# A change to a kernel

A Trainium2 kernel in raw Bass. Each change is traced through the code before it is run; then its result is given, and at the end why.

## The inputs

From the reference program:

~~~python
D_MODEL = 1024
BATCH = 1
SEQ = 256
DEPTH = 2
CHUNK = 64
HEAD_DIM = 64
N_MIXERS = 4
HEADS_PER_GROUP = 4
GROUP_W = HEADS_PER_GROUP * HEAD_DIM
D_MIX = N_MIXERS * GROUP_W
Q_BLOCK = 128
SWA_KV_HEADS = 2
SWA_WINDOW_CHUNKS = 2
KV_W_SWA = SWA_KV_HEADS * HEAD_DIM
CHUNK_LEFT = 8
REL_CLIP = 128
ALIBI_MAX_BIAS = 8.0
D_FF_DENSE = 2816
N_EXPERTS = 8
TOP_K = 2
D_FF_EXPERT = 3584
RMS_EPS = 1e-6
COL_SIZES = (GROUP_W, GROUP_W, GROUP_W,
             GROUP_W, KV_W_SWA, KV_W_SWA,
             GROUP_W, GROUP_W, GROUP_W,
             GROUP_W, GROUP_W, GROUP_W, HEADS_PER_GROUP)
IN_COLS = sum(COL_SIZES)
kernel_name = "hybrid_chunk_causal_parallel_heads_moe"
_drawn_inputs = setup_inputs
def setup_inputs(seed: int = 0) -> dict:
    key = jax.random.key(seed)
    ks = jax.random.split(key, 20)
    n_dense = (DEPTH + 1) // 2
    n_moe = DEPTH // 2
    nrm = jax.random.normal
    f32 = jnp.float32
    return {
        "x": nrm(ks[0], (BATCH, SEQ, D_MODEL), f32),
        "g_mix": 1.0 + 0.02 * nrm(ks[1], (DEPTH, D_MODEL), f32),
        "w_in": nrm(ks[2], (DEPTH, D_MODEL, IN_COLS), f32) * D_MODEL ** -0.5,
        "b_f": jnp.linspace(2.0, 6.0, HEADS_PER_GROUP, dtype=f32)[None, :] + 0.1 * nrm(ks[3], (DEPTH, HEADS_PER_GROUP), f32),
        "g_q": 1.0 + 0.02 * nrm(ks[4], (DEPTH, 3, HEAD_DIM), f32),
        "g_k": 1.0 + 0.02 * nrm(ks[5], (DEPTH, 3, HEAD_DIM), f32),
        "swa_sinks": 0.5 * nrm(ks[6], (DEPTH, HEADS_PER_GROUP), f32),
        "rel_bias": 0.5 * nrm(ks[7], (DEPTH, HEADS_PER_GROUP, 2 * REL_CLIP + 1), f32),
        "g_out": 1.0 + 0.02 * nrm(ks[8], (DEPTH, N_MIXERS, GROUP_W), f32),
        "w_out": nrm(ks[9], (DEPTH, D_MIX, D_MODEL), f32) * D_MIX ** -0.5,
        "g_ffn": 1.0 + 0.02 * nrm(ks[10], (DEPTH, D_MODEL), f32),
        "w_ff_gate": nrm(ks[11], (n_dense, D_MODEL, D_FF_DENSE), f32) * D_MODEL ** -0.5,
        "w_ff_up": nrm(ks[12], (n_dense, D_MODEL, D_FF_DENSE), f32) * D_MODEL ** -0.5,
        "w_ff_down": nrm(ks[13], (n_dense, D_FF_DENSE, D_MODEL), f32) * D_FF_DENSE ** -0.5,
        "w_router": nrm(ks[14], (n_moe, D_MODEL, N_EXPERTS), f32) * D_MODEL ** -0.5,
        "w_exp_gate": nrm(ks[15], (n_moe, N_EXPERTS, D_MODEL, D_FF_EXPERT), f32) * D_MODEL ** -0.5,
        "w_exp_up": nrm(ks[16], (n_moe, N_EXPERTS, D_MODEL, D_FF_EXPERT), f32) * D_MODEL ** -0.5,
        "w_exp_down": nrm(ks[17], (n_moe, N_EXPERTS, D_FF_EXPERT, D_MODEL), f32) * D_FF_EXPERT ** -0.5,
    }
def setup_inputs(seed=0):
    import zlib
    import numpy as np
    out = dict(_drawn_inputs(seed))
    spreads = {}
    factors = {'g_q': 2.763, 'swa_sinks': 4.963}
    for name, (base, spread) in spreads.items():
        noise = np.random.default_rng([zlib.crc32(name.encode()), seed]).standard_normal(out[name].shape)
        drawn = base * np.exp(spread * noise) if base else spread * noise
        out[name] = __import__('jax').numpy.asarray(drawn.astype(out[name].dtype))
    for name, factor in factors.items():
        out[name] = (out[name] * factor).astype(out[name].dtype)
    return out
~~~

## The kernel

This version passes the check below. Parts that the changes do not touch are left out, as marked.

~~~python
from contextlib import ExitStack
import numpy as np
import concourse.bass as bass
from concourse import mybir
ALU = mybir.AluOpType
ACT = mybir.ActivationFunctionType
AX = mybir.AxisListType
F32 = mybir.dt.float32
F32R = mybir.dt.float32r
I32 = mybir.dt.int32
ds = bass.ds
P = 128
T = 256
NT = T // P
D = 1024
KD = D // P
L = 2
H = 4
# ... lines 19 to 23 left out
FD = 2816
FE = 3584
E = 8
# ... lines 27 to 29 left out
SC = 3 * P
# ... lines 31 to 37 left out
WIN = [{}, {}]
_at = 0
for _g in ORDER:
    WIN[0][_g] = _at
    _at += KD * COLS[_g]
WIN[1]["D"] = 2 * UNIT
WIN[1]["A"] = WIN[1]["D"] + KD * COLS["D"]
WIN[1]["C"] = 0
WIN[1]["B"] = 8 * UNIT
HANKEL = [_at, WIN[1]["A"] + KD * COLS["A"]]
# ... lines 48 to 51 left out
FT = 512
# ... lines 53 to 74 left out
C_ID, C_UP, C_NEGLOW = 0, 128, 128 + 257
C_AMASK = C_NEGLOW + 256
C_ANEG, C_CAUSAL, C_BLOCK = C_AMASK + SC, C_AMASK + 2 * SC, C_AMASK + 3 * SC
C_ALIBI = C_AMASK + 4 * SC
C_IOTA = C_ALIBI + H * SC
C_REV = C_IOTA + P
C_TOK = C_REV + E
C_ALL = C_TOK + NT
G_MIX, G_FFN, G_OUT, G_Q, G_K = 0, L * KD, 2 * L * KD, 3 * L * KD, 3 * L * KD + 3 * L
# ... lines 84 to 86 left out
R_DIFF, R_MASK, R_ALL = 14, 15, 25
def shape_constants():
# ... lines 89 to 104 left out
    c[:, C_IOTA:C_IOTA + P] = np.arange(P)[None]
# ... lines 106 to 108 left out
def trunk(nc, x_in, g_mix, w_in, b_f, g_q, g_k, swa_sinks, rel_bias, g_out, w_out, g_ffn,
          w_ff_gate, w_ff_up, w_ff_down, w_router, w_exp_gate, w_exp_up, w_exp_down, consts, out):
    with ExitStack() as ctx:
# ... lines 112 to 127 left out
        hT, hT_r = sb_both("hT", [P, KD, T])
        con = sb("con", [P, C_ALL])
# ... lines 130 to 148 left out
        wr = sb("wr", [P, KD, E])
# ... lines 150 to 175 left out
        mask = sb("mask", [P, NT, E])
        gates = sb("gates", [P, NT, E])
        slot = sb("slot", [P, NT, E])
# ... lines 179 to 188 left out
        ps = ctx.enter_context(nc.psum_tensor("ps", [P, 8, 512], F32))
        def scratch(l, n, size=H * SC):
            at = WIN[l]["D"] + n * H * SC
            return wmem[:, at:at + size]
        assert 4 * H * SC <= KD * COLS["D"]
# ... lines 194 to 196 left out
        assert all(5 * UNIT <= at and at + H * T <= 6 * UNIT for at in HANKEL)
# ... lines 198 to 203 left out
        def slots(a, part):
            return a[:, part * KD * P:(part + 1) * KD * P].rearrange("p (k t) -> p k t", t=P)
# ... lines 206 to 211 left out
        sel = osf[:, 0:T].rearrange("p (a t) -> p a t", t=P)
        selg = osf[:, T:2 * T].rearrange("p (a t) -> p a t", t=P)
        back = con[:, C_ALIBI:C_ALIBI + T]
        rows = con[:, C_ALIBI + T:C_ALIBI + T + D]
        ye = con[:, C_AMASK:C_AMASK + D]
# ... lines 217 to 219 left out
        def win(l, g):
            return wmem[:, WIN[l][g]:WIN[l][g] + KD * COLS[g]].rearrange("p (k c) -> p k c", k=KD)
        def unit(u, k=KD, cols=FT):
            return wmem[:, u * UNIT:u * UNIT + k * cols].rearrange("p (k c) -> p k c", k=k)
        wo = wmem[:, 6 * UNIT:8 * UNIT].rearrange("p (k c) -> p k c", k=KD)
# ... lines 225 to 233 left out
        s_raw = [[sem(f"set_{i}_{kind}_loaded") for kind in ("gate", "up", "down")] for i in range(2)]
        hi_ready = [sem(f"high_{kind}_ready") for kind in ("gate", "up", "down")]
        lo_ready = [sem(f"low_{kind}_ready") for kind in ("gate", "up", "down")]
# ... lines 237 to 287 left out
        r_pe = sem("router_pe_step")
        r_dve = sem("router_dve_step")
        r_act = sem("router_act_step")
        sel_ready = sem("selection_ready")
        gx_full = sem("gather_done")
        gx_dve = sem("gather_low_ready")
        gx_act = sem("gather_high_ready")
# ... lines 295 to 316 left out
        DENSE_STEPS = FD // FT + 1
        EXPERT_STEPS = FE // FT
        assert FD == (DENSE_STEPS - 1) * FT + FT // 2 and DENSE_STEPS % 2 == 0 and EXPERT_STEPS % 2 == 1
        MOE_STEPS = E * EXPERT_STEPS
        def steps(eng, one, n, first, use, parity):
            peeled = n if n == DENSE_STEPS else n - 4
            for s in range(peeled):
                one(s, (parity + s) % 2, first + s, use + (parity + s) // 2, None)
            if peeled == n:
                return
            with eng.Fori(0, 2) as i:
                for s in (peeled, peeled + 1):
                    one(s, (parity + s) % 2, eng.snap(i * 2 + (first + s)), eng.snap(i + (use + (parity + s) // 2)), i)
        def pairs(eng, body):
            with eng.Fori(0, E // 2) as pair:
                for p in range(2):
                    body(pair, p, eng.snap(pair * 2 + p), eng.snap(pair * (2 * EXPERT_STEPS) + (DENSE_STEPS + p * EXPERT_STEPS)),
                         eng.snap(pair * EXPERT_STEPS + (DENSE_STEPS // 2 + p * (EXPERT_STEPS // 2))))
# ... lines 335 to 352 left out
        def next_expert(eng, pair, p, run):
            if p == 0:
                run()
                return
            with eng.If(pair < E // 2 - 1):
                run()
            eng.end_ifs()
        def hidden_cols(s, dense):
            return FT // 2 if dense and s == 1 else FT
        def weight(u, kind, cols):
            k, c = (KD, cols) if kind < 2 else (cols // P, D)
            return units_r[u][:, 0:k * c].rearrange("p (k c) -> p k c", k=k)
        def quarter_r(u, q, cols):
            n = KD * cols // QUARTERS
            return units_r[u][:, q * n:(q + 1) * n]
        def quarter(u, q, cols):
            n = KD * cols // QUARTERS
            return wmem[:, u * UNIT + q * n:u * UNIT + (q + 1) * n]
        def scale_qk(eng, l, gi, g, t):
# ... lines 372 to 378 left out
            for b0, b1, s in ((0, 2, sq_), (2, nb, sk_)):
                dst = qkT[:, gi % 2, b0:b1, t * P:(t + 1) * P]
                src = bank((g, "qk", t))[:, b0 * P:b1 * P].rearrange("p (b c) -> p b c", c=P)
                if t == 0:
                    ins = eng.tensor_scalar(dst, src, s, None, ALU.mult)
                else:
                    ins = eng.activation(dst, src, ACT.Copy, scale=s)
            ins.then_inc(tr_free[FILL[g, "qk", t] % 2], 1)
# ... lines 387 to 390 left out
        def _(sp):
# ... lines 392 to 394 left out
            def load_w_in_d(l):
                for k0, k1, c0, c1, done in ((0, 4, 0, 2 * GW, s_win["D"]), (4, KD, 0, 2 * GW, s_wd[0]),
                                             (0, KD, 2 * GW, COLS["D"], s_wd[1])):
# ... lines 398 to 403 left out
            def load_up(w, l, i, kind, f0, cols=FT):
                sp.dma_start(unit(SETS[l][i][kind], KD, cols), w[:, ds(f0, cols)].rearrange("(k p) c -> p k c", p=P)) \
# ... lines 406 to 414 left out
            sp.dma_start(con[:, 0:P], consts[:, 0:P]).then_inc(s_id, 16)
# ... lines 416 to 424 left out
            sp.dma_start(con[:, P:C_ALL], consts[:, P:C_ALL]).then_inc(s_con, 16)
# ... lines 426 to 436 left out
            def first_steps(l, gate, up, down, second):
                cols = FT
                if l == 0:
                    load_up(gate, 0, 0, 0, 0, cols)
                sp.wait_ge(pr_full, l * NPF + PUNIT["A", 3] + 1)
                if l:
                    load_up(gate, 1, 0, 0, 0, cols)
                    sp.wait_ge(s_tabm, l + 1)
                    load_up(up, 1, 0, 1, 0, cols)
                sp.wait_ge(pr_full, l * NPF + PUNIT["C", 3] + 1)
                if l == 0:
                    load_up(up, 0, 0, 1, 0, cols)
                load_down(down, l, 0, 0, cols)
                sp.wait_ge(sc_full, l * NSU + SUSE["out"] + 1)
                load_up(gate, l, 1, 0, cols, second)
                load_up(up, l, 1, 1, cols, second)
# ... lines 453 to 463 left out
            for s in range(2, DENSE_STEPS):
                step(0, s % 2, (0, 1, 2), dense, s * FT - FT // 2, s)
            for done in (g_full, u_full, d_full):
                sp.wait_ge(done, 2 * (DENSE_STEPS - 1))
            load_w_in_d(1)
            load_w_in(1, "B")
            sp.wait_ge(g_full, 2 * DENSE_STEPS)
            sp.wait_ge(u_full, 2 * DENSE_STEPS)
# ... lines 472 to 474 left out
            sp.wait_ge(d_full, 2 * DENSE_STEPS)
# ... lines 476 to 478 left out
            for m in range(2, MOE_STEPS + 1):
                for kind, n in ((0, m), (1, m), (2, m - 1)):
                    if n == MOE_STEPS:
                        continue
                    e, s = divmod(n, EXPERT_STEPS)
                    step_ = DENSE_STEPS + n
# ... lines 485 to 494 left out
        def _(pe):
            ident = con[:, C_ID:C_ID + P]
            up = con[:, C_UP:C_UP + 257]
            neglow = con[:, C_NEGLOW:C_NEGLOW + 256]
# ... lines 499 to 512 left out
            def project(l, g, u):
# ... lines 514 to 524 left out
                for k in range(KD):
                    if u == 0 and g == "D" and k == 4:
                        pe.wait_ge(s_wd[0], 16 * (l + 1))
                    mm = pe.matmul(pbank(m)[:, 0:cols], hT[:, k, t * P:(t + 1) * P], win(l, g)[:, k, c0:c0 + cols],
                                   start=(k == 0), stop=(k == KD - 1))
# ... lines 530 to 545 left out
            def wait_scores_free(l, use):
                n = SUSE[use]
                if n:
                    pe.wait_ge(sc_free, l * NSU + n)
            def forget_sums(l):
# ... lines 551 to 554 left out
                for h in range(H):
                    pe.matmul(ps[:, 2 + h, 0:T], spbs[l][:, h, :], up[:, 1:1 + T], start=True, stop=False)
                    mm = pe.matmul(ps[:, 2 + h, P:T], spbs[l][:, H + h, :], up[:, 1:1 + P], start=False, stop=True)
                mm.then_inc(sc_full, 1)
            def scores(l, gi, g):
# ... lines 560 to 562 left out
                for h in range(H):
                    q, k = q_k(gi, g, h)
                    if g == "A":
                        pe.matmul(ps[:, 2 + h, 0:T], k[:, 0:P], q[:, 0:T], start=True, stop=True, skip_group_check=True)
                        mm = pe.matmul(ps[:, 2 + h, T:SC], k[:, P:T], q[:, P:T], start=False, stop=True,
                                       skip_group_check=True)
# ... lines 569 to 572 left out
            def stick_sums(l):
                pe.wait_ge(a_sp, 2 * (l + 1))
                pe.wait_ge(sc_free, l * NSU + SUSE["Aw"])
                for h in range(H):
                    o, sp_ = ps[:, 2 + h, :], L2s[l][:, h, :]
                    pe.matmul(o[:, 0:T], neglow[:, P:2 * P], sp_[:, 0:T], start=False, stop=True, skip_group_check=True)
                    pe.matmul(o[:, P:T], neglow[:, 0:P], sp_[:, T:SC], start=False, stop=True, skip_group_check=True)
                    mm = pe.matmul(o[:, T:SC], neglow[:, P:2 * P], sp_[:, T:SC], start=False, stop=True,
                                   skip_group_check=True)
# ... lines 582 to 684 left out
            def second_norm(l):
                norm(l, "y", (2, 3))
            def second_ready(l):
                emptied(pe, l, ("y", 2))
                emptied(pe, l, ("y", 3))
            def gate_up(l, i, step, bufs, src, t, cols, count, kinds=(0, 1)):
                for kind in kinds:
# ... lines 692 to 694 left out
                    for k in range(KD):
# ... lines 696 to 700 left out
                        mm = pe.matmul(o, xlk, hi[:, k, :], start=False, stop=(k == KD - 1))
# ... lines 702 to 707 left out
            def down(l, i, step, bufs, t, cols, done, count, first=False):
# ... lines 709 to 711 left out
                for b in range(blocks):
                    hhb, hlb = [a[:, bufs, b * P:(b + 1) * P] for a in (hh_r, hl_r)]
                    for half in range(2):
# ... lines 715 to 718 left out
                        pe.matmul(o, hhb, hi[:, b, c], start=(first and b == 0), stop=False, skip_group_check=True)
                        pe.matmul(o, hhb, lo[:, b, c], start=False, stop=False, skip_group_check=True)
                        mm = pe.matmul(o, hlb, hi[:, b, c], start=False, stop=(b == blocks - 1), skip_group_check=True)
                mm.then_inc(d_full, count)
            def all_tokens(l, n, first_step, use, parity):
                src = (xh_r, hT_r)
                def one(s, i, step, use_, _):
                    cols = hidden_cols(s, l == 0)
                    if l == 0 and s == 0:
                        gate_up(l, i, step, 0, src, 0, cols, 1, (0,))
                        second_norm(l)
                        gate_up(l, i, step, 0, src, 0, cols, 1, (1,))
                        second_ready(l)
# ... lines 732 to 738 left out
                    if s:
                        down(l, 1 - i, step - 1, 1, 1, hidden_cols(s - 1, l == 0), step * 2, 1, first=(s == 1))
                    transposes(0, cols, step * 2 + 1, 1)
                    gate_up(l, i, step, 1, src, 1, cols, 1)
                    down(l, i, step, 0, 0, cols, step * 2 + 1, 1, first=(s == 0))
                    transposes(1, cols, step * 2 + 2, 1)
                steps(pe, one, n, first_step, use, parity)
                down(l, (parity + n - 1) % 2, first_step + (n - 1), 1, 1, FT, first_step * 2 + 2 * n, 1)
            pe.wait_ge(s_id, 16)
            pe.wait_ge(s_gain, 16 * 7)
            pe.transpose(ps[:, 0, 0:G_ALL], grow, con[0:G_ALL, C_ID:C_ID + G_ALL]).then_inc(gains_T, 1)
# ... lines 750 to 770 stand in the diff
                    for b in range(4):
                        for t in range(NT):
                            mm = pe.matmul(ps[:, 4 + half, b * P:(b + 1) * P], xs[:, t, (4 * half + b) * P:(4 * half + b + 1) * P],
                                           sel[:, t, :], start=(t == 0), stop=(t == NT - 1))
                    mm.then_inc(gx_full, 1)
            def index(e):
                pe.wait_ge(sel_ready, e + 1)
                for t in range(NT):
                    mm = pe.matmul(ps[:, 4, 0:1], sel[:, t, :], con[:, C_TOK + t:C_TOK + t + 1], start=(t == 0),
                                   stop=(t == NT - 1))
                mm.then_inc(idx_full, 1)
            def row_transposes(e):
                pe.wait_ge(s_rows, 16 * e)
                for half in range(2):
                    for b in range(4):
                        k = 4 * half + b
                        mm = pe.transpose(ps[:, 4 + half, b * P:(b + 1) * P], rows[:, k * P:(k + 1) * P], ident)
                    mm.then_inc(gx_full, 1)
            def back_transposes(e):
                pe.wait_ge(gx_dve, e * KD + KD)
                for t in range(NT):
                    mm = pe.transpose(ps[:, 4, t * P:(t + 1) * P], selg[:, t, :], ident)
                mm.then_inc(back_full, 1)
            def half_up(m, kind):
# ... lines 795 to 803 stand in the diff
                    pe.matmul(o, xhk, hi[:, k, :], start=(k == 0), stop=False)
                    pe.matmul(o, xhk, lo[:, k, :], start=False, stop=False)
                    mm = pe.matmul(o, xlk, hi[:, k, :], start=False, stop=(k == KD - 1))
                mm.then_inc((g_full, u_full)[kind], 2)
            def scatter(e, t):
                pe.wait_ge(ye_dve, e + 1)
                pe.wait_ge(ye_act, e + 1)
                pe.wait_ge(gx_back, 1)
                if t:
                    pe.wait_ge(x_added, e * 4 + 6)
                for half in range(2):
                    pe.matmul(ps[:, 4 + half, :], back[:, t * P:(t + 1) * P], ye[:, half * 512:(half + 1) * 512],
                              start=True, stop=True).then_inc(e_full, 1)
            def slot_down(m):
                e, s = divmod(m, EXPERT_STEPS)
                step = DENSE_STEPS + m
                if s == 0 and e:
                    pe.wait_ge(ye_dve, e)
                    pe.wait_ge(ye_act, e)
                if m == 0:
# ... lines 824 to 830 stand in the diff
                    if e + 1 < E and s == 2:
                        index(e + 1)
                    if m == 1:
                        transposes(0, FT, DENSE_STEPS * 2 + 2, 2)
                    half_up(m, 1)
                    if m:
                        slot_down(m - 1)
                        transposes(m % 2, FT, (DENSE_STEPS + m) * 2 + 2, 2)
                    if e + 1 < E and s == 4:
                        row_transposes(e + 1)
                    if e + 2 == E and s == 5:
                        back_transposes(E - 1)
                slot_down(MOE_STEPS - 1)
                for t in range(NT):
# ... lines 845 to 854 stand in the diff
            def norm(l, name):
                y = name == "y"
                parts = y and l == 0
                def read(i):
                    t = i // 2
                    filled(act, l, (name, i))
                    for b in range(4):
                        k = 4 * (i % 2) + b
                        c = (G_FFN if y else G_MIX) + l * KD + k
                        ins = act.activation((xh_r if parts else hT)[:, k, t * P:(t + 1) * P],
                                             bank((name, i))[:, b * P:(b + 1) * P], ACT.Copy, scale=gT[:, c:c + 1])
                    ins.then_inc(xh_ready if parts else tr_free[1], 1)
# ... lines 867 to 908 left out
            def softmax(l, gi, g):
                act.wait_ge(m_ready, 3 * l + SOFT.index(g) + 1)
                for h in range(H):
                    for t in range(NT):
                        c0, c1 = (0, P) if t == 0 else (P, SC)
                        n = t * H + h
                        ins = act.activation(Lbufs[l][:, h, c0:c1], Lbufs[l][:, h, c0:c1], ACT.Exp, bias=nm[:, n:n + 1],
                                             accum_out=rsum[:, n:n + 1])
                    ins.then_inc(p_ready, 1)
# ... lines 918 to 934 left out
            def read_oT(l, g):
                filled(act, l, (g, "oT"))
                for kk in range(2):
                    k = 2 * CAT[g] + kk
                    c = G_OUT + l * 8 + k
                    ins = act.activation(oT[:, :, k * P:(k + 1) * P],
                                         bank((g, "oT"))[:, kk * T:(kk + 1) * T].rearrange("p (a c) -> p a c", a=NT),
                                         ACT.Copy, scale=gT[:, c:c + 1])
                ins.then_inc(tr_free[FILL[g, "oT"] % 2], 1)
# ... lines 944 to 976 left out
            def high(l, i, kind, step, use, cols=FT, first=False):
                act.wait_ge(s_raw[i][kind], (use + 1) * 16)
                if not first:
                    act.wait_ge((g_full, u_full, d_full)[kind], step * 2)
                for q in range(QUARTERS):
                    act.activation(quarter_r(HIGH[l][kind], q, cols), quarter(SETS[l][i][kind], q, cols),
                                   ACT.Copy).then_inc(hi_ready[kind], 1)
            def first_high(l):
                act.wait_ge(pr_full, l * NPF + PUNIT["B", 1] + 1)
                act.wait_ge(s_tabm, l + 1)
                for kind in range(2 - l):
                    high(l, 0, kind, l * DENSE_STEPS, l * (DENSE_STEPS // 2), hidden_cols(0, l == 0), first=True)
# ... lines 989 to 994 left out
            def all_tokens(l, n, first_step, use, parity):
                def one(s, i, step, use_, loop):
                    cols = hidden_cols(s, l == 0)
                    silu(0, step * 2 + 1, 1, cols)
                    high(l, i, 2, step, use_, cols, first=(s == 0 and l == 0))
                    hidden_high(0, step * 2 + 1, 1, cols)
                    after = hidden_cols(s + 1, l == 0)
                    unless_last(act, s, n, loop, lambda: high(l, 1 - i, 0, step + 1, use_ + i, after))
                    silu(1, step * 2 + 2, 1, cols)
                    unless_last(act, s, n, loop, lambda: high(l, 1 - i, 1, step + 1, use_ + i, after))
                    hidden_high(1, step * 2 + 2, 1, cols)
                steps(act, one, n, first_step, use, parity)
            attention(0)
            all_tokens(0, DENSE_STEPS, 0, 0, 0)
# ... lines 1009 to 1015 stand in the diff
                        act.wait_ge(gx_full, e * 2 + (k // 4 + 1))
                    c = G_FFN + KD + k
                    act.activation(xeh_r[e % 2][:, k, :], ps[:, 4 + k // 4, (k % 4) * P:(k % 4 + 1) * P], ACT.Copy,
                                   scale=gT[:, c:c + 1]).then_inc(gx_act, 1)
            def read_back():
                act.wait_ge(back_full, 1)
                act.activation(back, ps[:, 4, 0:T], ACT.Copy).then_inc(gx_back, 1)
            def read_out(e):
                act.wait_ge(d_full, (DENSE_STEPS + (e + 1) * EXPERT_STEPS) * 2)
                if e:
# ... lines 1026 to 1033 stand in the diff
                    silu(i, step * 2 + 2, 2, FT)
                    if m + 1 < MOE_STEPS:
                        for kind in range(2):
                            high(1, 1 - i, kind, step + 1, (step + 1) // 2)
                    if s == 0 and e:
                        read_out(e - 1)
                    hidden_high(i, step * 2 + 2, 2, FT)
                    high(1, i, 2, step, step // 2)
                    if e + 1 < E and s == 4:
                        gather_high(e + 1)
                    if e + 2 == E and s == 5:
# ... lines 1045 to 1058 stand in the diff
            pool.memset(picked[:], 0)
            pool.memset(spot[:], 0)
            pool.memset(mhalf[:], -0.5).then_inc(rx_part, 1)
            done = [1]
            def rstd(mean, total, scale, out_, part, ready, value):
                pool.tensor_scalar(mean, total, scale, EPS, ALU.mult, ALU.add).then_inc(part, 1)
                pool.wait_ge(part, value)
                n = mean.shape[-1]
                pool.tensor_tensor(out_, mean, mhalf[:, 0:n], ALU.pow).then_inc(ready, 1)
            def norm(l, name):
                n = 2 * l + (name == "y")
# ... lines 1070 to 1083 left out
            def extend():
                pool.wait_ge(s_rel, 16)
                pool.tensor_copy(ext_rows[:, RB - 1:EXT], ext_rows[:, RB - 2:RB - 1].broadcast_to([L * H, EXT - RB + 1])) \
# ... lines 1087 to 1092 left out
            for l in range(L):
# ... lines 1094 to 1096 left out
                for gi, g in enumerate(ORDER + [None]):
# ... lines 1098 to 1103 left out
                    if gi == 1:
# ... lines 1105 to 1109 left out
                        for h in range(H):
                            for c0, c1 in ((0, P), (P, SC)):
# ... lines 1112 to 1114 left out
                                ins = pool.tensor_tensor(tabCs[l][:, h, c0:c1], backward,
                                                         con[:, C_BLOCK + c0:C_BLOCK + c1], ALU.add)
                        ins.then_inc(s_tabm, 1)
# ... lines 1118 to 1142 left out
        def _(dve):
            def norm_scale(l, name, t):
                dve.wait_ge(rx_ready, NT * (2 * l + (name == "y")) + t + 1)
                dve.tensor_scalar(xs[:, t, :], x[:, t, :], rx[:, t:t + 1], None, ALU.mult).then_inc(xs_ready, 1)
            def norm_read(l, name, ts=range(NT)):
                c0 = (G_FFN if name == "y" else G_MIX) + l * KD
                if name == "y" and l == 0:
                    for i in [2 * t + half for t in ts for half in range(2)]:
                        t = i // 2
                        dve.wait_ge(xh_ready, i + 1)
                        for b in range(4):
                            k = 4 * (i % 2) + b
                            ins = dve.scalar_tensor_tensor(
                                out=hT_r[:, k, t * P:(t + 1) * P], in0=bank((name, i))[:, b * P:(b + 1) * P],
                                scalar=gT[:, c0 + k:c0 + k + 1], in1=xh_r[:, k, t * P:(t + 1) * P],
                                op0=ALU.mult, op1=ALU.subtract)
                        ins.then_inc(tr_free[i % 2], 1)
                    return
                for i in [2 * t for t in ts]:
                    t = i // 2
                    filled(dve, l, (name, i))
                    dve.tensor_tensor(hT[:, 0:4, t * P:(t + 1) * P], bank((name, i)).rearrange("p (b c) -> p b c", c=P),
                                      spread(gT[:, c0:c0 + 4], 4, P), ALU.mult).then_inc(tr_free[0], 1)
            def spread(ap, n, width):
                return ap.unsqueeze(2).broadcast_to([P, n, width])
            def read_unit(l, gi, g, u):
# ... lines 1169 to 1184 left out
                if g == "B":
                    for half in range(2):
                        src = pbank(m)[:, half * P:(half + 1) * P].rearrange("p (b c) -> p b c", c=HD)
                        dst = stage[:, u, 0:2 * P].rearrange("p (b a c) -> p b a c", b=2, a=2)[:, :, half, :]
                        dve.tensor_tensor(dst, src, spread(rq[:, u, 2 * half:2 * half + 2], 2, HD), ALU.mult)
                    dve.tensor_tensor(stage[:, u, 2 * P:3 * P].rearrange("p (h c) -> p h c", c=HD),
                                      pbank(m)[:, 2 * P:3 * P].rearrange("p (h c) -> p h c", c=HD),
                                      spread(rq[:, u, 4:6], 2, HD), ALU.mult)
                    filled(dve, l, (ORDER[gi - 2], "o"))
                    dve.tensor_copy(vbuf[:, gi % 2, u, 0:P], pbank(m)[:, 3 * P:4 * P]).then_inc(pr_free[m % 2], 1)
                else:
                    dve.tensor_tensor(stage[:, u, :].rearrange("p (h c) -> p h c", c=HD),
                                      pbank(m)[:, :].rearrange("p (h c) -> p h c", c=HD),
                                      spread(rq[:, u, :], 8, HD), ALU.mult).then_inc(pr_free[m % 2], 1)
            def forget(l):
                if not l:
                    dve.wait_ge(s_small, 16 * 3)
                    dve.tensor_scalar(nsink[:], sink[:], -1.0, None, ALU.mult).then_inc(gains, 1)
# ... lines 1203 to 1205 left out
                dve.tensor_tensor(fu[:], fraw[:], bfr[:, l:l + 1, :].broadcast_to([P, NT, H]), ALU.add).then_inc(f_dve, 1)
                dve.wait_ge(f_dve, 3 * l + 1)
                dve.tensor_scalar(fr[:], fu[:], -1.0, 0.0, ALU.mult, ALU.max).then_inc(f_dve, 1)
# ... lines 1209 to 1213 left out
            def table_d(l):
                dve.wait_ge(s_con, 16)
                dve.wait_ge(sc_full, l * NSU + SUSE["Dsum"] + 1)
                for c0, c1 in ((0, P), (P, SC)):
                    ins = dve.tensor_tensor(L2s[l][:, :, c0:c1], ps[:, 2:2 + H, 0:c1 - c0],
                                            con[:, C_CAUSAL + c0:C_CAUSAL + c1].unsqueeze(1).broadcast_to([P, H, c1 - c0]),
                                            ALU.add)
                ins.then_inc(sc_free, 1)
                dve.wait_ge(sc_free, l * NSU + SUSE["Dsum"] + 1)
            def softmax(l, gi, g):
# ... lines 1224 to 1226 left out
                if g == "B":
                    table = con[:, C_ALIBI:C_ALIBI + H * SC].rearrange("p (h c) -> p h c", h=H)
# ... lines 1229 to 1235 left out
                ins = dve.tensor_reduce(nm[:, H:2 * H], Lbufs[l][:, :, P:SC], AX.X, ALU.max, negate=True)
                if g == "B":
                    ins.then_inc(mx_part, 1)
# ... lines 1239 to 1244 left out
                else:
                    ins.then_inc(m_ready, 1)
# ... lines 1247 to 1262 left out
            def group_out(l, gi, g, meanwhile=None):
# ... lines 1264 to 1271 left out
                else:
                    dve.tensor_tensor(o, src, spread(rinv[:], 8, HD), ALU.mult).then_inc(tr_free[b], 1)
# ... lines 1274 to 1276 left out
                for t in range(NT):
                    dve.tensor_tensor_reduce(out=osq[:, t, :], in0=obuf[:, t, :], in1=obuf[:, t, :], scale=1.0, scalar=0.0,
                                             op0=ALU.mult, op1=ALU.add, accum_out=sso[:, t:t + 1]).then_inc(sso_ready, 1)
# ... lines 1280 to 1282 left out
                for t in range(NT):
                    ins = dve.tensor_scalar(obuf[:, t, :], obuf[:, t, :], ro[:, t:t + 1], None, ALU.mult)
                ins.then_inc(o_ready, 1)
            def add_out(l, t):
                if t:
                    dve.wait_ge(sc_full, (l + 1) * NSU)
                for half in range(2):
# ... lines 1290 to 1292 left out
                    ins = dve.tensor_tensor(xt, ps[:, 2 * t + half, :], xt, ALU.add)
                    if not t:
                        ins.then_inc(pr_free[half], 1)
                if t:
                    ins.then_inc(sc_free, 1)
            def attention(l):
# ... lines 1299 to 1325 left out
                low(l, 0, 0, l * DENSE_STEPS)
# ... lines 1327 to 1329 left out
                if l == 0:
                    low(0, 0, 1, 0)
# ... lines 1332 to 1335 left out
            def stick_softplus(l):
                m = con[:, C_AMASK:C_AMASK + SC].unsqueeze(1).broadcast_to([P, H, SC])
# ... lines 1338 to 1340 left out
                dve.tensor_tensor(L2s[l], L2s[l], m, ALU.mult).then_inc(a_sp, 1)
            def stick_logits(l, gi):
                m = con[:, C_ANEG:C_ANEG + SC].unsqueeze(1).broadcast_to([P, H, SC])
# ... lines 1344 to 1346 left out
            def low(l, i, kind, step, cols=FT):
                for q in range(QUARTERS):
                    dve.wait_ge(hi_ready[kind], step * QUARTERS + (q + 1))
                    u = SETS[l][i][kind]
                    dve.tensor_tensor(quarter_r(u, q, cols), quarter(u, q, cols),
                                      quarter_r(HIGH[l][kind], q, cols), ALU.subtract).then_inc(lo_ready[kind], 1)
            def hidden(bufs, done, count, cols):
                dve.wait_ge(silu_ready, done)
                dve.wait_ge(u_full, done)
                dve.tensor_tensor(hid[bufs][:, 0:cols], ps[:, 2 * bufs + 1, 0:cols], hid[bufs][:, 0:cols], ALU.mult) \
# ... lines 1357 to 1359 left out
                dve.tensor_tensor(hl_r[:, bufs, 0:cols], ps[:, 2 * bufs, 0:cols], hh_r[:, bufs, 0:cols],
                                  ALU.subtract).then_inc(hl_ready, count)
            def all_tokens(l, n, first_step, use, parity):
                def one(s, i, step, use_, loop):
                    cols = hidden_cols(s, l == 0)
                    hidden(0, step * 2 + 1, 1, cols)
                    low(l, i, 2, step, cols)
                    hidden_low(0, step * 2 + 1, 1, cols)
                    after = hidden_cols(s + 1, l == 0)
                    unless_last(dve, s, n, loop, lambda: low(l, 1 - i, 0, step + 1, after))
                    hidden(1, step * 2 + 2, 1, cols)
# ... lines 1371 to 1376 stand in the diff
                def done(ins):
                    count[0] += 1
                    ins.then_inc(r_dve, 1)
                    dve.wait_ge(r_dve, count[0])
                def first_largest(values, top, onehot):
                    done(dve.tensor_reduce(top[:], values[:], AX.X, ALU.max))
                    done(dve.tensor_tensor(tmp[:], values[:], spread(top[:], NT, E), ALU.is_equal))
                    done(dve.tensor_tensor(tmp[:], tmp[:], rev, ALU.mult))
                    done(dve.tensor_reduce(r1[:], tmp[:], AX.X, ALU.max))
                    done(dve.tensor_tensor(onehot[:], rev, spread(r1[:], NT, E), ALU.is_equal))
                dve.wait_ge(r_pe, 1)
                done(dve.tensor_copy(lg[:], ps[:, 0, 0:NT * E].rearrange("p (a e) -> p a e", e=E)))
                first_largest(lg, m1, one1)
                done(dve.tensor_scalar(tmp[:], one1[:], NEG, None, ALU.mult))
# ... lines 1391 to 1393 left out
                assert count[0] == R_DIFF
                done(dve.tensor_tensor(mask[:], one1[:], one2[:], ALU.add))
                assert count[0] == R_MASK
                dve.wait_ge(r_act, 1)
                done(dve.tensor_scalar(em1[:], em[:], 1.0, None, ALU.add))
                done(dve.reciprocal(p1[:], em1[:]))
                done(dve.tensor_tensor(p2[:], em[:], p1[:], ALU.mult))
                done(dve.tensor_tensor(gates[:], one1[:], spread(p1[:], NT, E), ALU.mult))
                done(dve.tensor_tensor(tmp[:], one2[:], spread(p2[:], NT, E), ALU.mult))
                done(dve.tensor_tensor(gates[:], gates[:], tmp[:], ALU.add))
                dve.wait_ge(r_pe, 2)
# ... lines 1405 to 1410 stand in the diff
            dve.wait_ge(gains_T, 1)
            dve.tensor_copy(gT[:], ps[:, 0, 0:G_ALL]).then_inc(gains, 1)
            dve.wait_ge(gains, 1)
            dve.tensor_scalar(gT[:, G_Q:G_K], gT[:, G_Q:G_K], SCALE, None, ALU.mult).then_inc(gains, 1)
            dve.wait_ge(gains, 2)
            for t in range(NT):
                norm_scale(0, "x", t)
            attention(0)
            all_tokens(0, DENSE_STEPS, 0, 0, 0)
            for t in range(NT):
                dve.wait_ge(d_full, 2 * DENSE_STEPS - 1 + t)
                for half in range(2):
                    xt = x[:, t, half * 512:(half + 1) * 512]
                    dve.tensor_tensor(xt, ps[:, YB[t] + half, :], xt, ALU.add).then_inc(x_added, 1)
# ... lines 1425 to 1438 stand in the diff
            def places():
                rev = con[:, C_REV:C_REV + E].unsqueeze(1).broadcast_to([P, NT, E])
                count = [0]
                def done(ins):
                    count[0] += 1
                    ins.then_inc(pos_step, 1)
                    dve.wait_ge(pos_step, count[0])
                done(dve.scalar_tensor_tensor(out=base[:], in0=rev, scalar=float(-P), in1=slot[:], op0=ALU.mult, op1=ALU.add))
                done(dve.tensor_scalar(base[:], base[:], float(P * E), None, ALU.add))
                for j, one in ((0, one1), (1, one2)):
                    done(dve.tensor_tensor(chosen[:], one[:], base[:], ALU.mult))
                    done(dve.tensor_reduce(place[:, j, :], chosen[:, :, 0:E - 1], AX.X, ALU.add))
                    done(dve.tensor_reduce(hit[:, j, :], one[:, :, 0:E - 1], AX.X, ALU.add))
                for j, p in ((0, p1), (1, p2)):
                    done(dve.tensor_tensor(share[:, j, :], hit[:, j, :], p[:], ALU.mult))
                    done(dve.tensor_tensor(other[:], hit[:, j, :], place[:, 1 - j, :], ALU.mult))
                    done(dve.tensor_tensor(other[:], place[:, 1 - j, :], other[:], ALU.subtract))
                    done(dve.tensor_tensor(spot[:, j, :], place[:, j, :], other[:], ALU.add))
                dve.tensor_copy(other[:], hit[:, 0, :]).then_inc(pos_ready, 1)
            def add_picked(t):
                dve.wait_ge(s_pick, 16 * 2 * (t + 1))
                for j in range(2):
                    if j:
                        dve.wait_ge(x_added, 4 + (E - 1) * (2 * t + 1))
                    dve.scalar_tensor_tensor(out=x[:, t, :], in0=xs[:, j, :], scalar=share[:, j, t:t + 1], in1=x[:, t, :],
                                             op0=ALU.mult, op1=ALU.add).then_inc(x_added, E - 1)
                dve.wait_ge(x_added, 4 + (E - 1) * (2 * t + 2))
                dve.tensor_copy(other[:, 0:1], share[:, 0, 0:1]).then_inc(pick_added, 1)
# ... lines 1467 to 1474 stand in the diff
            def read_out(e):
                dve.wait_ge(d_full, (DENSE_STEPS + (e + 1) * EXPERT_STEPS) * 2)
                if e:
                    dve.wait_ge(s_kept, 16 * e)
                dve.tensor_copy(ye[:, 0:512], ps[:, 6, :]).then_inc(ye_dve, 1)
            def add_out_slots(e, t):
                for half in range(2):
                    xt = x[:, t, half * 512:(half + 1) * 512]
# ... lines 1483 to 1491 stand in the diff
                    if m + 1 < MOE_STEPS:
                        low(1, 1 - i, 0, step + 1)
                    hidden(i, step * 2 + 2, 2, FT)
                    if e + 1 < E and s == 2:
                        row_numbers(e + 1)
                    if m + 1 < MOE_STEPS:
                        low(1, 1 - i, 1, step + 1)
                    if s == 0 and e:
                        read_out(e - 1)
                    hidden_low(i, step * 2 + 2, 2, FT)
                    low(1, i, 2, step)
                    if e + 1 < E and s == 0:
                        select(e + 1)
# ... lines 1505 to 1507 left out
                        add_picked((s - 3) // 2)
                    if e + 1 < E and s == 4:
                        gather_low(e + 1)
                read_out(E - 1)
                for t in range(NT):
                    add_out_slots(E - 1, t)
            def tokens_path():
                dve.tensor_copy(other[:], p1[:]).then_inc(idx_ready, E - 1)
                dve.tensor_copy(r1[:], p1[:]).then_inc(ye_dve, E - 1)
                dve.tensor_copy(m1[:], p1[:]).then_inc(pos_ready, 1)
                dve.tensor_copy(m2[:], p1[:]).then_inc(pick_added, 1)
# ... lines 1519 to 1525 stand in the diff
                        for half in range(2):
# ... lines 1527 to 1534 stand in the diff
_OUTS = [((1, 256, 1024), "float32")]
def kernel(**inputs):
    import numpy as _np
    import concourse.bacc as _bacc
    from concourse import mybir as _mybir
    from concourse.bass_utils import run_bass_kernel_spmd as _run
    nc = _bacc.Bacc("TRN2", target_bir_lowering=False, num_devices=1)
    arrays, args = {}, []
    given = {name: inputs[name] for name in _INS}
    given["consts"] = shape_constants()
# ... lines 1545 to 1555 left out
~~~

## The check

Each version is built for the chip and then run in the instruction-level simulator with its race detector on. The run must end, and the outputs must be finite and agree with the reference within bounds. A version can fail by a data race, a semaphore race, a deadlock, NaN or inf, wrong values, a read of memory that it has not written, or a refusal by the build. The simulator fills memory that was never written with NaN and refuses most reads of bytes that still belong to an earlier tile. The race detector takes semaphore waits and drains, with what follows from them, as order. Queue order serves between TensorE's matmuls and transposes, except in the row-tile case below; on another engine it does not order a compute instruction's write after an earlier compute instruction's read, whatever the distance. It also counts as data races, when nothing orders them, two engines on one PSUM bank and 32-partition quadrant, reads included; two matmuls from different row tiles of one tiling mode into one bank and quadrant; and two Pool instructions in which different Q7 cores both read or both write the same 16 partitions, the cores being counted from each operand's start partition. A wait on an engine's compute instruction covers its earlier compute instructions. Most reads of SBUF or PSUM bytes last written under another tensor's name are refused, padding included.

## Change 1, to the kernel above

~~~diff
--- before.py
+++ after.py
@@ -750,21 +750,23 @@
             attention(0)
             all_tokens(0, DENSE_STEPS, 0, 0, 0)
             attention(1)
-            second_norm(1)
-            second_ready(1)
             pe.wait_ge(s_wr, 16)
             for t in range(NT):
+                if t:
+                    second_norm(1)
+                    second_ready(1)
                 for k in range(KD):
                     mm = pe.matmul(ps[:, 0, t * E:(t + 1) * E], hT[:, k, t * P:(t + 1) * P], wr[:, k, :],
                                    start=(k == 0), stop=(k == KD - 1))
             mm.then_inc(r_pe, 1)
             pe.wait_ge(r_dve, R_MASK)
-            pe.matmul(ps[:, 1, 0:E], up[:, 0:P], mask[:, 0, :], start=True, stop=True)
-            pe.matmul(ps[:, 1, E:2 * E], up[:, P + 1:2 * P + 1], mask[:, 0, :], start=True, stop=False)
-            pe.matmul(ps[:, 1, E:2 * E], up[:, 0:P], mask[:, 1, :], start=False, stop=True)
-            pe.matmul(ps[:, 1, 2 * E:3 * E], up[:, P + 1:2 * P + 1], mask[:, 0, :], start=True, stop=False)
-            pe.matmul(ps[:, 1, 2 * E:3 * E], up[:, P + 1:2 * P + 1], mask[:, 1, :], start=False, stop=True).then_inc(r_pe, 1)
-            pe.wait_ge(r_dve, R_ALL)
+            every = up[:, P + 1:2 * P + 1]
+            both = mask[:].rearrange("p a e -> p (a e)")
+            pe.matmul(ps[:, 1, 0:2 * E], up[:, 0:P], both, start=True, stop=False, skip_group_check=True)
+            pe.matmul(ps[:, 1, E:3 * E].rearrange("p (a e) -> p a e", e=E), every, mask[:, 0:1, :].broadcast_to([P, 2, E]),
+                      start=False, stop=False, skip_group_check=True)
+            pe.matmul(ps[:, 1, 2 * E:3 * E], every, mask[:, 1, :], start=False, stop=True, skip_group_check=True) \
+                .then_inc(r_pe, 1)
             def gather(e):
                 pe.wait_ge(sel_ready, e + 1)
                 for half in range(2):
@@ -795,9 +797,11 @@
                 e, s = divmod(m, EXPERT_STEPS)
                 hi, lo = weight(HIGH[1][kind], kind, FT), weight(SETS[1][m % 2][kind], kind, FT)
                 o = ps[:, 2 * (m % 2) + kind, :]
-                if kind == 0 and s == 0:
+                if kind == 0 and s == 0 and e:
                     pe.wait_ge(gx_dve, e * KD + KD)
                 for k in range(KD):
+                    if kind == 0 and m == 0:
+                        pe.wait_ge(gx_dve, k + 1)
                     if k % 2 == 0:
                         pe.wait_ge(lo_ready[kind], (DENSE_STEPS + m) * QUARTERS + k // 2 + 1)
                     xhk, xlk = xeh_r[e % 2][:, k, :], xel_r[e % 2][:, k, :]
@@ -824,7 +828,6 @@
                     pe.wait_ge(x_added, 4)
                 down(1, m % 2, step, m % 2, 0, FT, step * 2 + 2, 2, first=(s == 0))
             def slots_path():
-                gather(0)
                 for m in range(MOE_STEPS):
                     e, s = divmod(m, EXPERT_STEPS)
                     half_up(m, 0)
@@ -845,10 +848,13 @@
                     scatter(E - 1, t)
             def tokens_path():
                 pe.wait_ge(all_low, 1)
+                pe.wait_ge(gx_dve, KD)
                 def expert(pair, p, e, first_step, use):
                     pe.wait_ge(x_added, e * 4 + 4)
                     all_tokens(1, EXPERT_STEPS, first_step, use, p)
                 pairs(pe, expert)
+            gather(0)
+            pe.wait_ge(r_dve, R_ALL)
             by_most(pe, slots_path, tokens_path)
         @block.scalar
         def _(act):
@@ -1009,7 +1015,6 @@
             attention(1)
             act.wait_ge(r_dve, R_DIFF)
             act.activation(em[:], dm[:], ACT.Exp).then_inc(r_act, 1)
-            act.wait_ge(r_dve, R_ALL)
             def gather_high(e):
                 for k in range(KD):
                     if k % 4 == 0:
@@ -1026,8 +1031,6 @@
                     act.wait_ge(s_kept, 16 * e)
                 act.activation(ye[:, 512:1024], ps[:, 7, :], ACT.Copy).then_inc(ye_act, 1)
             def slots_path():
-                high(1, 0, 1, DENSE_STEPS, DENSE_STEPS // 2)
-                gather_high(0)
                 for m in range(MOE_STEPS):
                     e, s = divmod(m, EXPERT_STEPS)
                     i, step = m % 2, DENSE_STEPS + m
@@ -1045,14 +1048,19 @@
                         read_back()
                 read_out(E - 1)
             def tokens_path():
+                act.wait_ge(gx_dve, KD)
                 act.activation(xh_r, hT[:], ACT.Copy).then_inc(all_high, 1)
                 act.activation(em[:], dm[:], ACT.Copy).then_inc(ye_act, E - 1)
                 def expert(pair, p, e, first_step, use):
-                    high(1, p, 1, first_step, use)
                     all_tokens(1, EXPERT_STEPS, first_step, use, p)
-                    next_expert(act, pair, p,
-                                lambda: high(1, 1 - p, 0, first_step + EXPERT_STEPS, use + (EXPERT_STEPS + p) // 2))
+                    def first_of_next():
+                        for kind in range(2):
+                            high(1, 1 - p, kind, first_step + EXPERT_STEPS, use + (EXPERT_STEPS + p) // 2)
+                    next_expert(act, pair, p, first_of_next)
                 pairs(act, expert)
+            high(1, 0, 1, DENSE_STEPS, DENSE_STEPS // 2)
+            gather_high(0)
+            act.wait_ge(r_dve, R_ALL)
             by_most(act, slots_path, tokens_path)
         @block.gpsimd
         def _(pool):
@@ -1371,6 +1379,14 @@
                     unless_last(dve, s, n, loop, lambda: low(l, 1 - i, 1, step + 1, after))
                     hidden_low(1, step * 2 + 2, 1, cols)
                 steps(dve, one, n, first_step, use, parity)
+            def select(e):
+                iota = con[:, C_IOTA:C_IOTA + P]
+                for t in range(NT):
+                    at, gate = slot[:, t, e:e + 1], gates[:, t, e:e + 1]
+                    ins = dve.tensor_scalar(sel[:, t, :], iota, at, None, ALU.is_equal)
+                    if e + 1 == E:
+                        ins = dve.tensor_scalar(selg[:, t, :], iota, at, gate, ALU.is_equal, ALU.mult)
+                ins.then_inc(sel_ready, 1)
             def router():
                 rev = con[:, C_REV:C_REV + E].unsqueeze(1).broadcast_to([P, NT, E])
                 count = [0]
@@ -1405,6 +1421,7 @@
                 done(dve.scalar_tensor_tensor(out=slot[:], in0=ps[:, 1, 0:NT * E].rearrange("p (a e) -> p a e", e=E),
                                               scalar=1.0, in1=mask[:], op0=ALU.add, op1=ALU.mult))
                 done(dve.tensor_scalar(slot[:], slot[:], -1.0, None, ALU.add))
+                select(0)
                 done(dve.tensor_reduce(most[:], ps[:, 1, NT * E:(NT + 1) * E], AX.X, ALU.max))
                 done(dve.tensor_copy(cmax[:], most[:]))
                 assert count[0] == R_ALL
@@ -1425,14 +1442,6 @@
                 norm_scale(1, "x", t)
             attention(1)
             router()
-            def select(e):
-                iota = con[:, C_IOTA:C_IOTA + P]
-                for t in range(NT):
-                    at, gate = slot[:, t, e:e + 1], gates[:, t, e:e + 1]
-                    ins = dve.tensor_scalar(sel[:, t, :], iota, at, None, ALU.is_equal)
-                    if e + 1 == E:
-                        ins = dve.tensor_scalar(selg[:, t, :], iota, at, gate, ALU.is_equal, ALU.mult)
-                ins.then_inc(sel_ready, 1)
             def row_numbers(e):
                 dve.wait_ge(idx_full, e)
                 dve.tensor_copy(picked[:, e:e + 1], ps[:, 4, 0:1]).then_inc(idx_ready, 1)
@@ -1467,8 +1476,7 @@
             def gather_low(e):
                 for k in range(KD):
                     c = G_FFN + KD + k
-                    if k % 4 == 0:
-                        dve.wait_ge(gx_act, e * KD + (k + 4))
+                    dve.wait_ge(gx_act, e * KD + k + 1)
                     dve.scalar_tensor_tensor(out=xel_r[e % 2][:, k, :], in0=ps[:, 4 + k // 4, (k % 4) * P:(k % 4 + 1) * P],
                                              scalar=gT[:, c:c + 1], in1=xeh_r[e % 2][:, k, :], op0=ALU.mult, op1=ALU.subtract) \
                         .then_inc(gx_dve, 1)
@@ -1483,9 +1491,6 @@
                     dve.wait_ge(e_full, 2 * t + half + 1)
                     dve.tensor_tensor(xt, ps[:, 4 + half, :], xt, ALU.add).then_inc(x_added, 1)
             def slots_path():
-                select(0)
-                low(1, 0, 1, DENSE_STEPS)
-                gather_low(0)
                 for m in range(MOE_STEPS):
                     e, s = divmod(m, EXPERT_STEPS)
                     i, step = m % 2, DENSE_STEPS + m
@@ -1519,7 +1524,6 @@
                 dve.wait_ge(all_high, 1)
                 dve.tensor_tensor(hT_r[:], hT[:], xh_r, ALU.subtract).then_inc(all_low, 1)
                 def expert(pair, p, e, first_step, use):
-                    low(1, p, 1, first_step)
                     all_tokens(1, EXPERT_STEPS, first_step, use, p)
                     for t in range(NT):
                         dve.wait_ge(d_full, first_step * 2 + (2 * EXPERT_STEPS - 1 + t))
@@ -1527,8 +1531,13 @@
                             xt = x[:, t, half * 512:(half + 1) * 512]
                             dve.scalar_tensor_tensor(out=xt, in0=ps[:, YB[t] + half, :], scalar=gates[:, t, ds(e, 1)],
                                                      in1=xt, op0=ALU.mult, op1=ALU.add).then_inc(x_added, 1)
-                    next_expert(dve, pair, p, lambda: low(1, 1 - p, 0, first_step + EXPERT_STEPS))
+                    def first_of_next():
+                        for kind in range(2):
+                            low(1, 1 - p, kind, first_step + EXPERT_STEPS)
+                    next_expert(dve, pair, p, first_of_next)
                 pairs(dve, expert)
+            low(1, 0, 1, DENSE_STEPS)
+            gather_low(0)
             by_most(dve, slots_path, tokens_path)
 _INS = ["x", "g_mix", "w_in", "b_f", "g_q", "g_k", "swa_sinks", "rel_bias", "g_out", "w_out", "g_ffn",
         "w_ff_gate", "w_ff_up", "w_ff_down", "w_router", "w_exp_gate", "w_exp_up", "w_exp_down"]
~~~

### Trace

1. The hunks in order.
 - PE router: `second_norm(1)`/`second_ready(1)` move between the logits of t=0 and t=1 (bank 0, hT). The five count matmuls into bank 1 become three. `wait_ge(r_dve, R_ALL)` leaves this place.
 - PE `half_up`: for m=0, kind 0, the wait on `gx_dve` becomes one per k.
 - PE paths: `gather(0)` moves ahead of `by_most`, followed by the R_ALL wait. The tokens path gains `wait_ge(gx_dve, KD)`.
 - ACT: the R_ALL wait moves after `high(1, 0, 1, ...)` and `gather_high(0)`, both hoisted out of the path. The next expert's up weight is made in `first_of_next`.
 - DVE: `select` is defined earlier and `select(0)` runs inside `router`. `gather_low` waits for `e * KD + k + 1` at every k. `low(1,0,1)` and `gather_low(0)` are hoisted; `first_of_next` covers two kinds.

2. PE logits. t=0 reads `hT[:, k, 0:128]` and writes `ps[:, 0, 0:8]`. Then t=1's transposes and their waits, then `ps[:, 0, 8:16]`. Can the copies filling `hT[:, k, 128:256]` touch t=0's reads? No, the column ranges are disjoint. The second `start=True` clears bank 0's bits, but t=0's group has ended and its data stays. Is t=0's half of hT ready? That wait would lie in `attention(1)`, left out; layer 0's `gate_up` of t=0 also precedes `second_norm` there. `second_ready` precedes the t=1 matmuls and `r_pe` sits on the last of them, so the DVE's `r_pe >= 1` covers both halves.

3. Count matmuls in bank 1. `both` is mask as [128,16].
 - First, `start=True`: columns 0:16 hold up·mask0 and up·mask1, bits set.
 - Second, `start=False`, on 8:24 with mask0 repeated twice: 8:16 add, 16:24 have clear bits and overwrite.
 - Third adds every·mask1 to 16:24.
 The results equal the former five. The Trainium skill's PSUM page states this element-by-element rule: add where the bit is set, overwrite where it is clear. Columns 0:8 never get a `stop=True` of their own, but `forget_sums` leaves columns 0:P likewise and `table_d` reads them. The step-0 middle dimension is on the moving operand, with partitions in dim 0. Output and operand are both [128,2,8]. Nothing printed refuses that.

4. `select(0)` in `router`. It follows `done(... slot ... -1.0 ...)`, which waits on its own increment, so the scalar `slot[:, t, 0:1]` has landed. Iota lies at C_IOTA, beyond the con columns reused as rows, back and ye. With e=0 gates is not read. `sel_ready` becomes 1. The increment does not enter `count`, so R_ALL still equals the count.

5. `gather(0)` on PE waits `sel_ready >= 1`, reads xs (whose t=1 half the transposes have already consumed) and writes banks 4 and 5. The DVE's remaining router read is of bank 1. Earlier readers of banks 4 and 5 were attention's scores; the DVE wait covers its own earlier instructions. `gx_full` reaches 1 after bank 4 and 2 after bank 5. No cycle: select needs r_pe = 2, which PE issued before it, and r_act = 1, from ACT's Exp, which ACT issues before its `gather_high(0)`.

6. ACT order. Removing R_ALL before `high(1,0,1)`: could it overwrite weights PE still reads in attention(1)? `act.wait_ge(r_dve, R_DIFF)` comes first, and R_DIFF follows `dve.wait_ge(r_pe, 1)`, which covers PE's projections and out matmuls. `high` itself waits s_raw and `u_full >= 12`. That is closed.

7. `gather_high(0)` and `gather_low(0)`, run by hand.
 ACT: k=0 waits `gx_full >= 1`, then reads `ps[:, 4, 0:128]`, gx_act=1. k=1 reads `ps[:, 4, 128:256]` with no wait, since the wait comes only at a bank's start. k=2 and k=3 are also in bank 4. k=4 waits `gx_full >= 2` and goes to bank 5.
 DVE, new: k=0 waits `gx_act >= 1`, then reads `ps[:, 4, 0:128]` over all 128 partitions. At that moment ACT may be reading `ps[:, 4, 128:256]`, also 128 partitions.
 Does anything order ACT's k=1, 2, 3 reads against DVE's k=0 read? The DVE waits for count 1 only; ACT does not wait on gx_dve anywhere between. So nothing does.
 The old line `if k % 4 == 0: dve.wait_ge(gx_act, e * KD + (k + 4))` held DVE off until ACT's four reads of the bank were done. In the old order k=0 needed gx_act=4 and k=4 needed 8. In the new one DVE k=1 needs 2 while ACT k=2 is in bank 4, and bank 5 repeats it at k=4 to 6.
 Disjoint columns do not help. The PSUM page says two engines on one bank and quadrant collide, ScalarE read against VectorE read included, at disjoint columns too. The check counts reads as well.

8. Is this reached on every route? `gather_high(0)` and `gather_low(0)` now stand before `by_most`, so both paths run them. The slots path repeats the overlap for e=1 to 7. `norm_read` for layer 0 waits `xh_ready` i+1, once per bank, which shows the separation the new wait lacks.

9. Remaining places. `half_up` for m=0: k waits `gx_dve >= k+1`, and DVE k follows ACT k, so xeh and xel are both present. Kind 1 comes later on the same queue. Bank 0 was read by the DVE's lg copy, which R_ALL covers before `by_most`.
 Tokens path: `first_of_next` makes both kinds for the next expert on both engines, so each expert's two sets of increments remain. Whether xel_r aliases hT, which the tokens path reads afterwards, depends on left-out lines. It is not judged.

10. Weighing. Steps 2 to 6 show no fault in the printed lines. Step 7's overlap lacks any ordering and is met before either path begins. Forecast: the race detector reports ScalarE and VectorE reading bank 4 together, unordered, at the first expert's gather.

Verdict before the run: it fails with a data race (chance of passing: 4 in 100).

### Result

The version failed with a data race.

~~~text
PsumBankConflict: PSUM bank conflict (core 0): DVE READ(ps) and the earlier Activation READ(ps) both use PSUM bank 4, partitions 0-31, and nothing orders them: the earlier instruction is Activation instruction #293 and engine DVE is only synchronized with Activation instructions through #290.
Prior Instruction I-10039 : ACT Activation out=[dt.float32r@qkT_rounded_set+384:[[2048, 128], [1, 128]]] in=[dt.float32@ps_set+2432:[[4096, 128], [1, 128]], 0, dt.float32@gT_set+27:[[60, 128], [1, 1]], 0] func=ActivationFunctionType.Copy  update:S[gather_high_ready]++1
Current Instruction I-12793 : DVE TensorScalarPtr wait:S[gather_high_ready]>=1 out=[dt.float32r@qkT_rounded_set+1024:[[2048, 128], [1, 128]]] in=[dt.float32@ps_set+2048:[[4096, 128], [1, 128]], dt.float32@gT_set+24:[[60, 128], [1, 1]], dt.float32r@qkT_rounded_set:[[2048, 128], [1, 128]]] op0=AluOpType.mult reverse0=False op1=AluOpType.subtract reverse1=False apply_transpose=False is_tensor_scalar_addr=False is_scalar_tensor_tensor=True is_tensor_tensor_scan=False negate_second_output=False  update:S[gather_low_ready]++1
~~~

## Why change 1 failed

Another version passed the same check. Against the failing version:

~~~diff
--- before.py
+++ after.py
@@ -1476,7 +1476,8 @@
             def gather_low(e):
                 for k in range(KD):
                     c = G_FFN + KD + k
-                    dve.wait_ge(gx_act, e * KD + k + 1)
+                    if k % 4 == 0:
+                        dve.wait_ge(gx_act, e * KD + (k + 4))
                     dve.scalar_tensor_tensor(out=xel_r[e % 2][:, k, :], in0=ps[:, 4 + k // 4, (k % 4) * P:(k % 4 + 1) * P],
                                              scalar=gT[:, c:c + 1], in1=xeh_r[e % 2][:, k, :], op0=ALU.mult, op1=ALU.subtract) \
                         .then_inc(gx_dve, 1)
~~~

`gather_high` has ACT read four 128-column slices of each bank, k=0 to 3 in bank 4 and k=4 to 7 in bank 5, adding 1 to `gx_act` after each. The changed `gather_low` waits `dve.wait_ge(gx_act, e * KD + k + 1)`, so at e=0, k=0 it needs only 1, and ACT may still be reading bank 4.

The message names that pair. DVE I-12793 waits `S[gather_high_ready]>=1` and reads `ps_set+2048`, the start of bank 4. ACT I-10039 reads `ps_set+2432`; 2432 − 2048 = 384 columns, which is k=3. Its `gT_set+27` against +24 agrees. DVE is synchronized through #290, and #293 is three instructions later.

The deciding rule is in the PSUM page and in the check: no two engines on one bank and quadrant at once, for the check with nothing that orders them, reads included, whatever the columns.

The repair's `if k % 4 == 0:` with `e * KD + (k + 4)` makes DVE wait for 4 before bank 4 and for 8 before bank 5, so ACT has finished each bank. It cures the fault. It also stood in the kernel before the change.

The hazard is real on a chip where the two reads overlap in time: the PSUM page measured ScalarE-read with VectorE-read raising `PSUM_COLLISION`, with colliding readers mostly getting wrong data. This kernel on a chip: not run.

The trace in hindsight. The forecast was right. Step 7 decided it, from `k + 1` against the old `(k + 4)`. It asked about ACT's k=1, 2, 3 reads against DVE's k=0 read; the message reports the k=3 one.

The passing version keeps the three count matmuls, the moved `gather(0)` and the hoisted weight preparation, so the doubts on those in steps 2 to 6 are settled for the simulator. Step 9 left open whether `xel_r` lies over hT; the message prints expert 0's output, the only one gathered before the tokens path, under `qkT_rounded_set`, not hT. Steps 2 and 9 leaned on left-out lines and said so. No second fault was named.

To carry over. When a wait between a ScalarE reader and a VectorE reader of PSUM is made finer, check that its count still covers all the first engine's reads of the bank and quadrant, since data readiness per slice is not enough.
